# Hybrid attention, convolution, product-key experts and gated embedding layer

A Trainium2 kernel in Tile, and a series of changes to it. Each change is traced through the code, then its result is given.

The kernel normalises 512 tokens of width 1024, projects them with three float32r matmuls per product, runs four differential attention heads unit by unit, and adds a 31-tap convolution branch before the output projection. Top-16 routing then picks expert pairs: tokens 0 to 383 use dense gate tables with `up` and `down`, and the last 128 tokens use gathered rows in `sparse`. TensorE writes `bank` and `bank2` tiles in PSUM, and ScalarE and VectorE evacuate them, while GpSimd takes some subtractions, part of `rsqrt` and the indirect DMAs. Pools open and close on the left and right of SBUF as phases change. Tile orders all engines from the accesses to each tile, gives out slots per tag, and frees a tile after its accessors.

## The inputs

The reference program's inputs, by name, type and shape:

~~~text
x: float32 [1, 512, 1024]
p: float32 [1, 1, 512, 256]
attn_norm_g: float32 [1, 1024]
w_in: float32 [1, 1024, 2560]
lambda_q1: float32 [1, 64]
lambda_k1: float32 [1, 64]
lambda_q2: float32 [1, 64]
lambda_k2: float32 [1, 64]
subln_g: float32 [1, 128]
conv_w: float32 [1, 31, 512]
conv_b: float32 [1, 512]
conv_ln_g: float32 [1, 512]
conv_ln_b: float32 [1, 512]
w_out: float32 [1, 1024, 1024]
ffn_norm_g: float32 [1, 1024]
peer_wq: float32 [1, 1024, 2048]
peer_keys: float32 [1, 2, 128, 128]
peer_u: float32 [1, 16384, 1024]
peer_v: float32 [1, 16384, 1024]
ple_norm_g: float32 [1, 1024]
ple_w_gate: float32 [1, 1024, 1024]
ple_w_proj: float32 [1, 256, 1024]
final_norm_g: float32 [1024]
~~~

## The kernel

This version passes the check below.

~~~python
from contextlib import ExitStack
import numpy as np
import concourse.bass as bass
import concourse.tile as tile
from concourse import mybir
from concourse._compat import with_exitstack
F32 = mybir.dt.float32
F32R = mybir.dt.float32r
BF16 = mybir.dt.bfloat16
F16 = mybir.dt.float16
U32 = mybir.dt.uint32
I32 = mybir.dt.int32
AF = mybir.ActivationFunctionType
OP = mybir.AluOpType
AX = mybir.AxisListType
PSUM = bass.MemoryType.PSUM
S, D = 512, 1024
NT = S // 128
KT = D // 128
H, HD = 4, 64
TAPS = 31
NH, NK, TOPK = 8, 128, 16
HC = 2 * NH
NA = 3
TA = NA * 128
AHEAD = 24
SPILL = 16
GT = 32
NG = TA // GT
GB = 8
NTAP = 0
EMB0, EMBN, TAP0, TAPD = 7, 8, 4, 2
HOUT, EMB, MIX = 1, 6, 2
RATE, LATE = 1.3, 8
EVERY = 3
FIRST, STEP, PU = 12, 2, 34
ACT_EVERY = 4
GS = 16384.0
EPS = 1e-6
LAMBDA_INIT = 0.2
NEG = -3.0e38
class Stop(Exception):
    pass
def f32(ap):
    return ap.bitcast(F32)
@with_exitstack
def hymba_layer(ctx: ExitStack, tc: tile.TileContext, I, out, dbg=None, stop=None):
    nc = tc.nc
    dbg = dbg or {}
    V, A, P, T = nc.vector, nc.scalar, nc.gpsimd, nc.tensor
    def load(dst, src):
        nc.sync.dma_start(dst, src)
    def tap(name, ap):
        if name in dbg:
            nc.sync.dma_start(dbg[name], ap)
    def split(src, hi, lo):
        A.activation(hi, src, AF.Copy)
        V.tensor_tensor(lo, src, f32(hi), op=OP.subtract)
    def mm3(ps, wh, wl, xh, xl, first, last):
        T.matmul(ps, wh, xh, start=first, stop=False)
        T.matmul(ps, wh, xl, start=False, stop=False)
        T.matmul(ps, wl, xh, start=False, stop=last)
    def rsqrt(pool, v, scale, E=V):
        shape = list(v.shape)
        a, y, w = (pool.tile(shape, F32, name="rsq%d" % i, bufs=2) for i in range(3))
        V.tensor_scalar(a, v, scale, EPS, op0=OP.mult, op1=OP.add)
        V.tensor_scalar(w.bitcast(I32), a.bitcast(I32), 1, None, op0=OP.logical_shift_right)
        V.tensor_scalar(y.bitcast(I32), w.bitcast(I32), -1.0, float(0x5F3759DF), op0=OP.mult, op1=OP.add)
        for _ in range(3):
            if shape[1] == 1:
                E.scalar_tensor_tensor(w, y, a, y, op0=OP.mult, op1=OP.mult)
            else:
                E.tensor_tensor(w, y, y, op=OP.mult)
                E.tensor_tensor(w, w, a, op=OP.mult)
            E.tensor_scalar(w, w, -0.5, 1.5, op0=OP.mult, op1=OP.add)
            E.tensor_tensor(y, y, w, op=OP.mult)
        return y
    const = ctx.enter_context(tc.tile_pool(name="const", bufs=1))
    def cload(name, shape, src, pool=None):
        t = (pool or att).tile(shape, F32, name=name)
        load(t, src)
        return t
    psf = tc.alloc_tile_pool(name="psf", bufs=6, space=PSUM)
    def bank():
        return psf.tile([128, 512], F32, name="bank")
    def bank2():
        return psf.tile([128, 512], F32, name="bank2", bufs=2)
    mid = tc.alloc_tile_pool(name="mid", bufs=1)
    cH = mid.tile([128, KT, S], F32R, name="cH")
    cL = mid.tile([128, KT, S], F32R, name="cL")
    cy = mid.tile([128, 4, S], F32, name="cy")
    att = tc.alloc_tile_pool(name="att", bufs=1, side="right")
    inp = tc.alloc_tile_pool(name="inp", bufs=1)
    g1 = cload("g1", [128, KT], I["g1"])
    xTs = []
    for k in range(KT):
        xT = inp.tile([128, S], F32, name="xT", bufs=3)
        load(xT, I["xT"][:, k])
        xTs.append(xT)
    ones = const.tile([128, 128], F32, name="ones")
    V.memset(ones, 1.0)
    eps = const.tile([128, 1], F32, name="eps")
    V.memset(eps, EPS)
    aH = inp.tile([128, KT, S], F32R, name="aH")
    aL = inp.tile([128, KT, S], F32R, name="aL")
    for k in range(KT):
        A.activation(aH[:, k], xTs[k], AF.Identity, scale=g1[:, k:k + 1])
        V.scalar_tensor_tensor(aL[:, k], xTs[k], g1[:, k:k + 1], f32(aH[:, k]), op0=OP.mult, op1=OP.subtract)
    def weight(src, shape):
        raw = inp.tile(shape, F32, name="wraw", bufs=3)
        load(raw, src)
        hi = inp.tile(shape, F32R, name="whi", bufs=2)
        lo = inp.tile(shape, F32R, name="wlo", bufs=2)
        split(raw, hi, lo)
        return hi, lo
    def proj(i):
        hi, lo = weight(I["w_in"][i], [128, KT, 128])
        ps = bank()
        for k in range(KT):
            mm3(ps, hi[:, k], lo[:, k], aH[:, k], aL[:, k], k == 0, k == KT - 1)
        return ps
    PADW = TAPS - 1
    u = mid.tile([128, 4, PADW + S], F32, name="u")
    V.memset(u[:, :, 0:PADW], 0.0)
    qz = att.tile([128, H, 2, S], F32, name="qz")
    for h in range(H):
        P.memset(qz[64:128, h, 0], 0.0)
        P.memset(qz[0:64, h, 1], 0.0)
    kr = att.tile([128, H, S], F32, name="kr")
    vn = att.tile([128, NT, S], F32, name="vn")
    pgs = proj(12 + 4)
    ident = cload("ident", [128, 128], I["ident"], const)
    iota = cload("iota", [128, 128], I["iota"].to_broadcast([128, 128]), const)
    convw = cload("convw", [128, 4, TAPS], I["convw"], mid)
    convb = cload("convb", [128, 4], I["convb"], mid)
    r1 = att.tile([128, S], F32, name="r1")
    ss = att.tile([128, NT, 2], F32, name="ss")
    for t in range(NT):
        for n in range(2):
            xt = inp.tile([128, S], F32, name="xT", bufs=3)
            load(xt, I["x"][t * 128:t * 128 + 128, n * S:n * S + S])
            A.activation(xt, xt, AF.Square, accum_out=ss[:, t, n:n + 1])
    rn = att.tile([128, NT], F32, name="rn")
    V.tensor_tensor(rn, ss[:, :, 0], ss[:, :, 1], op=OP.add)
    rn = rsqrt(att, rn, 1.0 / D)
    rp = bank2()
    for t in range(NT):
        rb = inp.tile([128, 128], F32, name="rb", bufs=2)
        V.tensor_scalar(rb, ones, rn[:, t:t + 1], None, op0=OP.mult)
        T.matmul(rp[:, t * 128:t * 128 + 128], rb, ident, start=True, stop=True)
    A.activation(r1, rp, AF.Copy)
    for ct in range(4):
        pg = pgs if ct == 0 else proj(12 + 4 + ct)
        sg = inp.tile([128, S], F32, name="sg", bufs=2)
        V.tensor_tensor(sg, pg, r1, op=OP.mult)
        A.activation(sg, sg, AF.Sigmoid)
        pv = proj(12 + ct)
        cvr = inp.tile([128, S], F32, name="cvr", bufs=2)
        V.tensor_tensor(cvr, pv, r1, op=OP.mult)
        V.tensor_tensor(u[:, ct, PADW:], cvr, sg, op=OP.mult)
    perm = cload("perm", [128, 128], I["perm"])
    cos = cload("cos", [128, S], I["cos"])
    sin = cload("sin", [128, S], I["sin"])
    cmask = cload("cmask", [128, 128], I["cmask"])
    clng = cload("clng", [128, 4], I["clng"], mid)
    clnb = cload("clnb", [128, 4], I["clnb"], mid)
    subg = cload("subg", [128, 1], I["subg"])
    lams = cload("lams", [128, 4, HD], I["lams"].to_broadcast([128, 4, HD]))
    maskb = att.tile([128, 128], BF16, name="maskb")
    identb = att.tile([128, 128], BF16, name="identb")
    A.activation(maskb, cmask, AF.Copy)
    A.activation(identb, ident, AF.Copy)
    V.tensor_tensor(cos, cos, r1, op=OP.mult)
    V.tensor_tensor(sin, sin, r1, op=OP.mult)
    lp = att.tile([128, 2, HD], F32, name="lp")
    lam = att.tile([128, 4], F32, name="lam")
    V.tensor_tensor(lp, lams[:, 0::2], lams[:, 1::2], op=OP.mult)
    V.tensor_reduce(lam[:, 0:2], lp, axis=AX.X, op=OP.add)
    A.activation(lam[:, 0:2], lam[:, 0:2], AF.Exp)
    V.tensor_tensor(lam[:, 2:3], lam[:, 1:2], lam[:, 0:1], op=OP.subtract)
    V.tensor_scalar(lam[:, 3:4], lam[:, 2:3], -LAMBDA_INIT, None, op0=OP.add)
    nlam = lam[:, 3:4]
    V.tensor_scalar(subg, subg, 1.0 - LAMBDA_INIT, None, op0=OP.mult)
    vps = [bank() for _ in range(NT)]
    for k2 in range(KT // 2):
        hi, lo = weight(I["w_v"][k2], [128, 2, S])
        for j in range(2):
            k = 2 * k2 + j
            for t in range(NT):
                sl = slice(t * 128, t * 128 + 128)
                mm3(vps[t], aH[:, k, sl], aL[:, k, sl], hi[:, j], lo[:, j], k == 0, k == KT - 1)
    for t in range(NT):
        A.activation(vn[:, t], vps[t], AF.Identity, scale=rn[:, t:t + 1])
    def qk(h):
        for isk in range(2):
            ps = proj(4 * isk + h)
            raw = inp.tile([128, S], F32, name="qraw", bufs=2)
            A.activation(raw, ps, AF.Copy, scale=1.0 if isk else HD ** -0.5)
            pp = bank2()
            T.matmul(pp, perm, raw, start=True, stop=True)
            rot = inp.tile([128, S], F32, name="rot", bufs=2)
            V.tensor_tensor(rot, pp, sin, op=OP.mult)
            V.tensor_tensor(raw, raw, cos, op=OP.mult)
            if isk:
                V.tensor_tensor(kr[:, h], raw, rot, op=OP.add)
            else:
                for c in range(2):
                    sl = slice(c * HD, c * HD + HD)
                    V.tensor_tensor(qz[sl, h, c], raw[sl], rot[sl], op=OP.add)
    zz = att.tile([128, H, NT, 5], F32, name="zz")
    obank, un = {}, {}
    def att_scores(h, t):
        W = (t + 1) * 128
        pr = []
        for c in range(2):
            ps = bank()
            T.matmul(ps[:, :W], qz[:, h, c, t * 128:W], kr[:, h, :W], start=True, stop=False)
            T.matmul(ps[:, t * 128:W], identb, maskb, start=False, stop=True)
            nm = att.tile([128, 1], F32, name="nm", bufs=8)
            V.tensor_reduce(nm, ps[:, :W], axis=AX.X, op=OP.max, negate=True)
            p = att.tile([128, S], F32, name="p%d" % c, bufs=MIX + 2)
            A.activation(p[:, :W], ps[:, :W], AF.Exp, bias=nm, accum_out=zz[:, h, t, c:c + 1])
            pr.append(p)
        un[h, t] = pr
    def att_mix(h, t):
        W = (t + 1) * 128
        z = zz[:, h, t]
        pr = un[h, t]
        V.reciprocal(z[:, 2:4], z[:, 0:2])
        V.tensor_scalar(z[:, 4:5], z[:, 3:4], z[:, 0:1], nlam, op0=OP.mult, op1=OP.mult)
        V.scalar_tensor_tensor(pr[0][:, :W], pr[1][:, :W], z[:, 4:5], pr[0][:, :W], op0=OP.mult, op1=OP.add)
        tp = bank()
        for kb in range(t + 1):
            T.transpose(tp[:, kb * 128:kb * 128 + 128], pr[0][:, kb * 128:kb * 128 + 128], ident)
        aT = att.tile([128, S], F32, name="aT", bufs=2)
        A.activation(aT[:, :W], tp[:, :W], AF.Copy)
        un[h, t] = aT
    def att_value(h, t):
        if t == 0:
            obank[h] = bank2()
        aT = un.pop((h, t))
        for kb in range(t + 1):
            T.matmul(obank[h][:, t * 128:t * 128 + 128], aT[:, kb * 128:kb * 128 + 128],
                     vn[:, kb, h * 128:h * 128 + 128], start=kb == 0, stop=kb == t)
        if t == NT - 1:
            sub_norm(h)
    ob = {}
    def sub_norm(h):
        osb = att.tile([128, NT, 128], F32, name="osb", bufs=2)
        of = att.tile([128, NT], F32, name="of", bufs=2)
        for t in range(NT):
            A.activation(osb[:, t], obank[h][:, t * 128:t * 128 + 128], AF.Square, scale=zz[:, h, t, 2:3], accum_out=of[:, t:t + 1])
        of = rsqrt(att, of, 1.0 / 128, P)
        V.tensor_tensor(of, of, zz[:, h, :, 2], op=OP.mult)
        V.tensor_tensor(osb, obank[h].rearrange("p (t v) -> p t v", t=NT), of[:, :, None].to_broadcast([128, NT, 128]), op=OP.mult)
        ob[h] = osb
    def head_out(h):
        tp = bank()
        for t in range(NT):
            T.transpose(tp[:, t * 128:t * 128 + 128], ob[h][:, t], ident)
        A.activation(cH[:, h], tp, AF.Identity, scale=subg)
        V.scalar_tensor_tensor(cL[:, h], tp, subg, f32(cH[:, h]), op0=OP.mult, op1=OP.subtract)
    emb = []
    def embed_load():
        pv, wv = (I[i].rearrange("(k p) n -> p k n", p=128) for i in ("pT", "wp"))
        for src in (pv, wv[:, :, 0:512], wv[:, :, 512:]):
            emb.append(inp.tile([128, KT, 128], F32, name="wraw", bufs=3).rearrange("p (k a) c -> p k (a c)", k=2))
            load(emb[-1], src)
    ed = tc.dram_tile([NT, 128, D], F32, name="e_spill")
    def embed(t, n):
        ps = bank()
        for k in range(2):
            T.matmul(ps, emb[0][:, k, t * 128:t * 128 + 128], emb[1 + n][:, k], start=k == 0, stop=k == 1)
        es = inp.tile([128, S], F32, name="cvr", bufs=2)
        A.activation(es, ps, AF.Copy)
        load(ed[t, :, n * 512:n * 512 + 512], es)
    cps = {}
    def taps(ct):
        if NTAP:
            cps[ct] = bank()
            for j in range(TAPS - NTAP, TAPS):
                dg = inp.tile([128, 128], F32, name="dg", bufs=4)
                A.activation(dg, ident, AF.Copy, scale=convw[:, ct, j:j + 1])
                T.matmul(cps[ct], dg, u[:, ct, j:j + S], start=j == TAPS - NTAP, stop=j == TAPS - 1)
    units = [(h, t) for h in range(H) for t in range(NT)]
    emb_at = list(range(EMB0, EMB0 + EMBN))
    tap_at = list(range(TAP0, TAP0 + 4 * TAPD, TAPD))
    qk(0)
    qk(1)
    for i in range(len(units) + MIX + 1):
        if i < len(units):
            h, t = units[i]
            att_scores(h, t)
            if t == 1 and h + 2 < H:
                qk(h + 2)
        if 0 <= i - MIX < len(units):
            att_mix(*units[i - MIX])
        if 0 <= i - MIX - 1:
            h, t = units[i - MIX - 1]
            att_value(h, t)
            if t == HOUT and h > 0:
                head_out(h - 1)
        if i == EMB:
            embed_load()
        if i in tap_at:
            taps(tap_at.index(i))
        if i in emb_at:
            embed(*divmod(emb_at.index(i), 2))
    for i in range(len(emb_at), 8):
        embed(*divmod(i, 2))
    head_out(H - 1)
    tap("kr", kr)
    tap("vn", vn)
    inp.release()
    att.release()
    wop = tc.alloc_tile_pool(name="wop", bufs=1, reuse_waits="tile")
    woH, woL = [], []
    for k in range(KT):
        raw = wop.tile([128, D], F32, name="woraw", bufs=2)
        load(raw, I["w_out"][k * 128:(k + 1) * 128])
        woH.append(wop.tile([128, D], F32R, name="woH%d" % k))
        woL.append(wop.tile([128, D], F32R, name="woL%d" % k))
        split(raw, woH[k], woL[k])
    for ct in range(4):
        V.tensor_scalar(cy[:, ct], u[:, ct, 0:S], convw[:, ct, 0:1], convb[:, ct:ct + 1], op0=OP.mult, op1=OP.add)
        for j in range(1, TAPS - NTAP):
            V.scalar_tensor_tensor(cy[:, ct], u[:, ct, j:j + S], convw[:, ct, j:j + 1], cy[:, ct], op0=OP.mult, op1=OP.add)
        if NTAP:
            V.tensor_tensor(cy[:, ct], cy[:, ct], cps[ct], op=OP.add)
    tap("cy", cy)
    mean = bank2()
    for ct in range(4):
        T.matmul(mean, ones, cy[:, ct], start=ct == 0, stop=ct == 3)
    mu = wop.tile([128, S], F32, name="mu")
    A.activation(mu, mean, AF.Copy, scale=1.0 / 512)
    var = bank2()
    for ct in range(4):
        V.tensor_tensor(cy[:, ct], cy[:, ct], mu, op=OP.subtract)
        sq = wop.tile([128, S], F32, name="csq", bufs=2)
        A.activation(sq, cy[:, ct], AF.Square)
        T.matmul(var, ones, sq, start=ct == 0, stop=ct == 3)
    A.activation(mu, var, AF.Sqrt, bias=eps, scale=1.0 / 512)
    V.reciprocal(mu, mu)
    for ct in range(4):
        V.tensor_tensor(cy[:, ct], cy[:, ct], mu, op=OP.mult)
        A.activation(cy[:, ct], cy[:, ct], AF.Silu, scale=clng[:, ct:ct + 1], bias=clnb[:, ct:ct + 1])
        split(cy[:, ct], cH[:, H + ct], cL[:, H + ct])
    hd = tc.dram_tile([NT, 128, D], F32, name="h1_spill")
    ad = tc.dram_tile([SPILL, 128, TA], F32, name="a_spill")
    gd = tc.dram_tile([NG, 128, NK, GT], F32, name="g_spill")
    mB = const.tile([128, D], F32, name="mB")
    bidx = const.tile([128, NH * TOPK], U32, name="bidx")
    bgate = const.tile([128, NH * TOPK], F32, name="bgate")
    mhl = tc.alloc_tile_pool(name="mhl", bufs=1, side="right", reuse_waits="tile")
    mTH = mhl.tile([128, KT, S], F32R, name="mTH")
    mTL = mhl.tile([128, KT, S], F32R, name="mTL")
    op = tc.alloc_tile_pool(name="op", bufs=2, reuse_waits="tile")
    fg = op.tile([128, D], F32, name="fg", bufs=1)
    load(fg, I["fg"].to_broadcast([128, D]))
    pss = {}
    def outp(t, n, k0, k1):
        if k0 == 0:
            pss[t, n] = bank()
        sl = slice(t * 128, t * 128 + 128)
        ns = slice(n * 512, n * 512 + 512)
        for k in range(k0, k1):
            mm3(pss[t, n], cH[:, k, sl], cL[:, k, sl], woH[k][:, ns], woL[k][:, ns], k == 0, k == KT - 1)
    ms = {}
    def norm2(t):
        sl = slice(t * 128, t * 128 + 128)
        xt = op.tile([128, D], F32, name="xt")
        load(xt, I["x"][sl])
        h1 = op.tile([128, D], F32, name="h1")
        for n in range(2):
            ns = slice(n * 512, n * 512 + 512)
            V.tensor_tensor(h1[:, ns], pss[t, n], xt[:, ns], op=OP.add)
        load(hd[t], h1)
        rs = op.tile([128, 1], F32, name="rs")
        A.activation(xt, h1, AF.Square, accum_out=rs)
        rs = rsqrt(op, rs, 1.0 / D)
        ms[t] = mB if t == NA else op.tile([128, D], F32, name="m")
        V.scalar_tensor_tensor(ms[t], h1, rs, fg, op0=OP.mult, op1=OP.mult)
    def turn(t):
        sl = slice(t * 128, t * 128 + 128)
        for g in range(2):
            tp = bank2()
            for j in range(4):
                k = 4 * g + j
                T.transpose(tp[:, j * 128:j * 128 + 128], ms[t][:, k * 128:k * 128 + 128], ident)
            tv = tp.rearrange("p (k t) -> p k t", k=4)
            ks = slice(4 * g, 4 * g + 4)
            A.activation(mTH[:, ks, sl], tv, AF.Copy)
            V.tensor_tensor(mTL[:, ks, sl], tv, f32(mTH[:, ks, sl]), op=OP.subtract)
    for k0, k1 in ((0, H - 1), (H - 1, H)):
        for t in range(NA):
            for n in range(2):
                outp(t, n, k0, k1)
    for t in range(NA):
        for n in range(2):
            outp(t, n, H, KT)
        norm2(t)
    tap("cH", f32(cH))
    for n in range(2):
        outp(NA, n, 0, KT)
    for t in range(NA):
        turn(t)
    norm2(NA)
    turn(NA)
    tap("mTH", f32(mTH))
    tap("mTL", f32(mTL))
    tap("mB", mB)
    op.release()
    wop.release()
    mid.release()
    psf.release()
    if stop == "front":
        return mhl.release()
    psu = ctx.enter_context(tc.tile_pool(name="psu", bufs=2, space=PSUM, reuse_waits="tile"))
    psr = tc.alloc_tile_pool(name="psr", bufs=6, space=PSUM, reuse_waits="tile")
    def rbank():
        return psr.tile([128, 512], F32, name="rbank")
    gap = tc.alloc_tile_pool(name="gap", bufs=AHEAD, reuse_waits="tile")
    rbp = tc.alloc_tile_pool(name="rbp", bufs=1, side="right", reuse_waits="tile")
    urp = tc.alloc_tile_pool(name="urp", bufs=2, side="right", reuse_waits="tile")
    rt = tc.alloc_tile_pool(name="rt", bufs=1, reuse_waits="tile")
    wqp = tc.alloc_tile_pool(name="wqp", bufs=2, reuse_waits="tile")
    keysT = wqp.tile([128, 2, NK], F32, name="keysT", bufs=1)
    load(keysT, I["keysT"])
    def store(pool, n):
        return (pool.tile([128, n, NH, 2, TOPK], F32, name="sv"), pool.tile([128, n, NH, 2, TOPK], U32, name="si"),
                pool.tile([128, n, NH, TOPK], F32, name="cs"), pool.tile([128, n, NH, TOPK], U32, name="ci"))
    setA, setB = store(rt, NA), store(rbp, 1)
    sB = rbp.tile([128, NH, 2, NK], F32, name="sB")
    jrep = rbp.tile([128, TOPK, 128], F16, name="jrep")
    A.activation(jrep, iota[:, 0:TOPK, None].to_broadcast([128, TOPK, 128]), AF.Copy)
    ne1 = rt.tile([128, NA, 128], F32, name="ne1")
    e1T = rt.tile([128, NA, 128], F16, name="e1T")
    e2T = rt.tile([128, NA, 128], F16, name="e2T")
    gTH = rt.tile([128, NA, 128], F16, name="gTH")
    gTL = rt.tile([128, NA, 128], F16, name="gTL")
    irep = rt.tile([128, 128, 2], F16, name="irep")
    A.activation(irep, iota[:, :, None].to_broadcast([128, 128, 2]), AF.Copy)
    def top16(src, vals, idx, n):
        scr = rbp.tile([128, 128], F32, name="tscr", bufs=2)
        V.max(vals[:, 0:8], src)
        V.max_index(idx[:, 0:8], vals[:, 0:8], src)
        V.match_replace(scr[:, :n], vals[:, 0:8], src, NEG)
        V.max(vals[:, 8:16], scr[:, :n])
        V.max_index(idx[:, 8:16], vals[:, 8:16], scr[:, :n])
    NC0, NCAND = 4 * TOPK, 4 * TOPK + 12 * 4
    def pairs(st, t, h):
        sv, si, cs, ci = st
        cand = rbp.tile([128, NCAND], F32, name="cand", bufs=2)
        V.tensor_tensor(cand[:, 0:NC0].rearrange("p (a b) -> p a b", a=4), sv[:, t, h, 0, 0:4][:, :, None].to_broadcast([128, 4, TOPK]),
                        sv[:, t, h, 1][:, None, :].to_broadcast([128, 4, TOPK]), op=OP.add)
        V.tensor_tensor(cand[:, NC0:].rearrange("p (a b) -> p a b", a=12), sv[:, t, h, 0, 4:TOPK][:, :, None].to_broadcast([128, 12, 4]),
                        sv[:, t, h, 1, 0:4][:, None, :].to_broadcast([128, 12, 4]), op=OP.add)
        top16(cand, cs[:, t, h], ci[:, t, h], NCAND)
    def decode(st, t):
        sv, si, cs, ci = st
        ef = rbp.tile([128, 3, NH * TOPK], F32, name="ef")
        s16 = rbp.tile([128, 2, TOPK, NH], F16, name="s16")
        V.tensor_copy(s16, si[:, t].rearrange("p h c j -> p c j h"))
        late, fa, fb = (rbp.tile([128, TOPK, NH], F32, name="dc%d" % i) for i in range(3))
        iu = rbp.tile([128, NH, TOPK], U32, name="iu")
        iv = iu.rearrange("p h k -> p k h")
        V.tensor_scalar(late, ci[:, t].rearrange("p h k -> p k h"), float(NC0), None, op0=OP.is_ge)
        for c in range(2):
            if c == 0:
                V.tensor_scalar(iu, ci[:, t], 4, None, op0=OP.logical_shift_right)
                V.tensor_copy(fa, iv)
                V.tensor_scalar(iu, ci[:, t], 2, None, op0=OP.logical_shift_right)
                V.scalar_tensor_tensor(fb, iv, -12.0, fa, op0=OP.add, op1=OP.subtract)
            else:
                V.tensor_scalar(iu, ci[:, t], 15, None, op0=OP.bitwise_and)
                V.tensor_copy(fa, iv)
                V.tensor_scalar(iu, ci[:, t], 3, None, op0=OP.bitwise_and)
                V.tensor_tensor(fb, iv, fa, op=OP.subtract)
            V.tensor_tensor(fb, fb, late, op=OP.mult)
            fi = rbp.tile([128, TOPK, NH], F16, name="fi")
            V.tensor_tensor(fi, fa, fb, op=OP.add)
            eq = rbp.tile([128, TOPK, TOPK, NH], F16, name="eq")
            ev = eq.rearrange("p j k h -> p j (k h)")
            V.tensor_tensor(ev, jrep, fi.rearrange("p k h -> p (k h)")[:, None, :].to_broadcast([128, TOPK, 128]), op=OP.is_equal)
            V.tensor_tensor(eq, eq, s16[:, c][:, :, None, :].to_broadcast([128, TOPK, TOPK, NH]), op=OP.mult)
            for n in (8, 4, 2):
                V.tensor_tensor(ev[:, 0:n], ev[:, 0:n], ev[:, n:2 * n], op=OP.add)
            V.tensor_tensor(ef[:, c], ev[:, 0], ev[:, 1], op=OP.add)
        gt = rbp.tile([128, NH, TOPK], F32, name="gts")
        V.tensor_tensor(gt, cs[:, t], cs[:, t, :, 0:1].to_broadcast([128, NH, TOPK]), op=OP.subtract)
        A.activation(gt, gt, AF.Exp)
        gs = rbp.tile([128, NH], F32, name="gs")
        V.tensor_reduce(gs, gt, axis=AX.X, op=OP.add)
        V.reciprocal(gs, gs)
        V.tensor_tensor(ef[:, 2].rearrange("p (k h) -> p h k", h=NH), gt, gs[:, :, None].to_broadcast([128, NH, TOPK]), op=OP.mult)
        return ef
    def decodeA(t):
        ef = decode(setA, t)
        tp = rbank()
        for c in range(3):
            T.transpose(tp[:, c * 128:c * 128 + 128], ef[:, c], ident)
        A.activation(ne1[:, t], tp[:, 0:128], AF.Copy, scale=-1.0)
        A.activation(e1T[:, t], tp[:, 0:128], AF.Copy)
        A.activation(e2T[:, t], tp[:, 128:256], AF.Copy)
        A.activation(gTH[:, t], tp[:, 256:384], AF.Copy, scale=GS)
        V.scalar_tensor_tensor(gTL[:, t], tp[:, 256:384], GS, gTH[:, t], op0=OP.mult, op1=OP.subtract)
    def routeB():
        for h in range(NH):
            for c in range(2):
                top16(sB[:, h, c], setB[0][:, 0, h, c], setB[1][:, 0, h, c], 128)
            pairs(setB, 0, h)
        ef = decode(setB, 0)
        V.tensor_copy(bgate, ef[:, 2])
        V.scalar_tensor_tensor(ef[:, 0], ef[:, 0], float(NK), ef[:, 1], op0=OP.mult, op1=OP.add)
        V.tensor_copy(bidx, ef[:, 0])
    ga = {}
    spilled = {AHEAD + EVERY * i + EVERY - 1: i for i in range(SPILL)}
    first = list(range(AHEAD)) + list(spilled)
    def up(c):
        raw = urp.tile([128, KT, 128], F32, name="uraw", bufs=3)
        load(raw, I["ut"][c])
        hi = urp.tile([128, KT, 128], F32R, name="uhi")
        lo = urp.tile([128, KT, 128], F32R, name="ulo")
        A.activation(hi, raw, AF.Copy)
        (P if c in first[:PU] else V).tensor_tensor(lo, raw, f32(hi), op=OP.subtract)
        ps = psu.tile([128, 512], F32, name="ups")
        for k in range(KT):
            mm3(ps[:, :TA], hi[:, k], lo[:, k], mTH[:, k, :TA], mTL[:, k, :TA], k == 0, k == KT - 1)
        if c in spilled:
            av = urp.tile([128, TA], F32, name="av")
            A.activation(av, ps[:, :TA], AF.Gelu)
            load(ad[spilled[c]], av)
        else:
            ga[c] = gap.tile([128, TA], F32, name="ga")
            A.activation(ga[c], ps[:, :TA], AF.Gelu)
    for h in range(NH):
        for c in range(2):
            raw = wqp.tile([128, KT, 128], F32, name="qraw", bufs=3)
            load(raw, I["wq"][2 * h + c])
            hi = wqp.tile([128, KT, 128], F32R, name="qhi")
            lo = wqp.tile([128, KT, 128], F32R, name="qlo")
            A.activation(hi, raw, AF.Copy)
            P.tensor_tensor(lo, raw, f32(hi), op=OP.subtract)
            ps = rbank()
            for k in range(KT):
                mm3(ps, hi[:, k], lo[:, k], mTH[:, k], mTL[:, k], k == 0, k == KT - 1)
            qT = wqp.tile([128, S], F32, name="qT")
            A.activation(qT, ps, AF.Copy)
            sp = rbank()
            for t in range(NT):
                T.matmul(sp[:, t * 128:t * 128 + 128], qT[:, t * 128:t * 128 + 128], keysT[:, c], start=True, stop=True)
            A.activation(sB[:, h, c], sp[:, NA * 128:], AF.Copy)
            for t in range(NA):
                top16(sp[:, t * 128:t * 128 + 128], setA[0][:, t, h, c], setA[1][:, t, h, c], 128)
        for t in range(NA):
            pairs(setA, t, h)
    wqp.release()
    gst = tc.alloc_tile_pool(name="gst", bufs=2, reuse_waits="tile")
    for c in first[:FIRST]:
        up(c)
    nu = FIRST
    for t in range(NA):
        decodeA(t)
        for b in range(128 // GT):
            stage = gst.tile([128, NK, GT], F32, name="stage")
            for g in range(GT // GB):
                tk = b * GT + g * GB
                if g % STEP == 0 and nu < len(first):
                    up(first[nu])
                    nu += 1
                sh = [128, GB // 2, 128, 2]
                def pairwise(v):
                    return v[:, t, tk:tk + GB].rearrange("p (g i) -> p g i", i=2)[:, :, None, :].to_broadcast(sh)
                it = irep[:, None].to_broadcast(sh)
                if g % ACT_EVERY == ACT_EVERY - 1:
                    ab = gst.tile([128, GB, 128], F16, name="ab", bufs=1)
                    for j in range(GB):
                        A.activation(ab[:, j], iota, AF.Abs, bias=ne1[:, t, tk + j:tk + j + 1])
                    o1 = gst.tile([128, GB, 128], F16, name="o1a", bufs=1)
                    A.activation(o1, ab, AF.Relu, bias=ones[:, 0:1], scale=-1.0)
                    pick1 = [o1[:, j] for j in range(GB)]
                else:
                    o1 = gst.tile(sh, F16, name="o1v")
                    V.tensor_tensor(o1, it, pairwise(e1T), op=OP.is_equal)
                    pick1 = [o1[:, j // 2, :, j % 2] for j in range(GB)]
                eq = gst.tile(sh, F16, name="eq2", bufs=1)
                o2 = gst.tile([128, 2] + sh[1:], F16, name="o2")
                V.tensor_tensor(eq, it, pairwise(e2T), op=OP.is_equal)
                V.tensor_tensor(o2[:, 0], eq, pairwise(gTH), op=OP.mult)
                V.tensor_tensor(o2[:, 1], eq, pairwise(gTL), op=OP.mult)
                for q in range(GB // 4):
                    gb = rbank()
                    for j in range(4):
                        jj = 4 * q + j
                        for i in range(2):
                            T.matmul(gb[:, j * 128:j * 128 + 128], o2[:, i, jj // 2, :, jj % 2], pick1[jj], start=i == 0, stop=i == 1)
                    t0 = g * GB + 4 * q
                    A.activation(stage[:, :, t0:t0 + 4].rearrange("p e t -> p t e"),
                                 gb.rearrange("p (t e) -> p t e", t=4), AF.Copy, scale=1.0 / GS)
            load(gd[t * (128 // GT) + b], stage)
    gst.release()
    rt.release()
    psr.release()
    psy = tc.alloc_tile_pool(name="psy", bufs=1, space=PSUM, reuse_waits="tile")
    def ahead(c):
        if c in spilled:
            ga[c] = gap.tile([128, TA], F32, name="ga")
            load(ga[c], ad[spilled[c]])
        else:
            up(c)
    for c in first[nu:]:
        up(c)
    routeB()
    tap("bidx", bidx)
    tap("bgate", bgate)
    gp = tc.alloc_tile_pool(name="gp", bufs=1, reuse_waits="tile")
    ex = tc.alloc_tile_pool(name="ex", bufs=2, reuse_waits="tile")
    xr = tc.alloc_tile_pool(name="xr", bufs=2, reuse_waits="tile")
    y = [[psy.tile([128, 512], F32, name="y%d%d" % (t, n)) for n in range(2)] for t in range(NA)]
    ba = gp.tile([128, NH * TOPK], F32, name="ba")
    bh = gp.tile([128, NH * TOPK], F32, name="bh")
    acc = gp.tile([128, D], F32, name="acc")
    gt = {}
    def down_prep(c):
        if c % 4 == 0:
            gt[c // 4] = xr.tile([128, NG, 4, GT], F32, name="gt")
            load(gt[c // 4], gd[:, :, c:c + 4, :].rearrange("g p c t -> p g c t"))
        raw = xr.tile([128, D], F32, name="vraw", bufs=3)
        load(raw, I["v"][c * 128:c * 128 + 128])
        hi = ex.tile([128, D], F32R, name="vhi")
        lo = ex.tile([128, D], F32R, name="vlo")
        split(raw, hi, lo)
        hf = xr.tile([128, TA], F32, name="hf")
        hH = ex.tile([128, TA], F32R, name="hH")
        hL = ex.tile([128, TA], F32R, name="hL")
        V.tensor_tensor(hf.rearrange("p (g t) -> p g t", g=NG), ga.pop(c).rearrange("p (g t) -> p g t", g=NG), gt[c // 4][:, :, c % 4], op=OP.mult)
        split(hf, hH, hL)
        return hi, lo, hH, hL
    def down(c, t, hi, lo, hH, hL):
        sl = slice(t * 128, t * 128 + 128)
        for w, x, l in ((hH, hi, False), (hH, lo, False), (hL, hi, True)):
            for n in range(2):
                T.matmul(y[t][n], w[:, sl], x[:, n * 512:n * 512 + 512], start=c == 0 and w is hH and x is hi,
                         stop=c == NK - 1 and l)
    def new_row():
        return gp.tile([128, D], F32, name="row", bufs=4)
    def sparse(i):
        j = i % 128
        row = new_row()
        P.indirect_dma_start(out=row, out_offset=None, in_=I["u"] if i < 128 else I["v"],
                             in_offset=bass.IndirectOffsetOnAxis(ap=bidx[:, j:j + 1], axis=0))
        if i < 128:
            scr = gp.tile([128, D], F32, name="scr")
            tc.keep_in_program_order(V.scalar_tensor_tensor(scr, row, 1.0, mB, op0=OP.mult, op1=OP.mult, accum_out=ba[:, j:j + 1]))
            if j % 32 == 31:
                js = slice(j - 31, j + 1)
                A.activation(bh[:, js], ba[:, js], AF.Gelu)
                V.tensor_tensor(bh[:, js], bh[:, js], bgate[:, js], op=OP.mult)
        elif j == 0:
            V.tensor_scalar(acc, row, bh[:, 0:1], None, op0=OP.mult)
        else:
            tc.keep_in_program_order(V.scalar_tensor_tensor(acc, row, bh[:, j:j + 1], acc, op0=OP.mult, op1=OP.add))
    def ple(t, h2, pool, pbank):
        n_ = pool.tile([128, D], F32, name="n", bufs=1)
        rs = gp.tile([128, 3], F32, name="rs2", bufs=2)
        A.activation(n_, h2, AF.Square, accum_out=rs[:, 0:1])
        V.scalar_tensor_tensor(n_, h2, rsqrt(gp, rs[:, 0:1], 1.0 / D), pg, op0=OP.mult, op1=OP.mult)
        yield
        nH, nL = (pool.tile([128, KT, 128], F32R, name=i) for i in ("nH", "nL"))
        for g in range(2):
            tp = pbank()
            for j in range(4):
                k = 4 * g + j
                T.transpose(tp[:, j * 128:j * 128 + 128], n_[:, k * 128:k * 128 + 128], ident)
            split(tp.rearrange("p (k t) -> p k t", k=4), nH[:, 4 * g:4 * g + 4], nL[:, 4 * g:4 * g + 4])
        et = pool.tile([128, D], F32, name="et", bufs=1)
        load(et, ed[t])
        yield
        for n in range(2):
            ns = slice(n * 512, n * 512 + 512)
            gps = pbank()
            for k in range(KT):
                mm3(gps, nH[:, k], nL[:, k], wgH[:, k, ns], wgL[:, k, ns], k == 0, k == KT - 1)
            sg = pool.tile([128, 512], F32, name="sg", bufs=1)
            A.activation(sg, gps, AF.Sigmoid)
            V.tensor_tensor(sg, sg, et[:, ns], op=OP.mult)
            V.tensor_tensor(h2[:, ns], h2[:, ns], sg, op=OP.add)
            A.activation(et[:, ns], h2[:, ns], AF.Square, accum_out=rs[:, 1 + n:2 + n])
            yield
        V.tensor_tensor(rs[:, 1:2], rs[:, 1:2], rs[:, 2:3], op=OP.add)
        inv = rsqrt(gp, rs[:, 1:2], 1.0 / D)
        for n in range(2):
            ns = slice(n * 512, n * 512 + 512)
            V.scalar_tensor_tensor(h2[:, ns], h2[:, ns], inv, fin[:, ns], op0=OP.mult, op1=OP.mult)
            load(out[t * 128:t * 128 + 128, ns], h2[:, ns])
        yield
    nxt = 0
    NU = NK - AHEAD
    def sched(c):
        return RATE * (c + 1 + sum(n not in spilled for n in range(AHEAD, AHEAD + min(c + 1, NU)))) - LATE
    def ups():
        return psu.tile([128, 512], F32, name="ups")
    h2 = [None] * NT
    for c in range(NK):
        if c < NU:
            ahead(AHEAD + c)
        parts = down_prep(c)
        if c < NK - 2:
            for t in range(NA):
                down(c, t, *parts)
        elif c == NK - 2:
            last = parts
        while nxt < 256 and nxt < sched(c):
            sparse(nxt)
            nxt += 1
        if c == NU - 1:
            urp.release()
            rbp.release()
            mhl.release()
            tw = tc.alloc_tile_pool(name="tw", bufs=1, side="right", reuse_waits="tile")
            wgH = tw.tile([128, KT, D], F32R, name="wgH")
            wgL = tw.tile([128, KT, D], F32R, name="wgL")
            pg = tw.tile([128, D], F32, name="pg")
            load(pg, I["pg"].to_broadcast([128, D]))
            fin = tw.tile([128, D], F32, name="fin")
            load(fin, I["fin"].to_broadcast([128, D]))
        if NU <= c < NU + 2 * KT and (c - NU) % 2 == 0:
            k = (c - NU) // 2
            raw = tw.tile([128, D], F32, name="et")
            load(raw, I["wg"][k * 128:(k + 1) * 128])
            split(raw, wgH[:, k], wgL[:, k])
        if c == NU + 12:
            assert nxt == 256
            h1 = new_row()
            load(h1, hd[NA])
            V.tensor_tensor(acc, acc, h1, op=OP.add)
            tap("h2_3", acc)
            gB = ple(NA, acc, tw, ups)
            next(gB)
            for t in range(NA):
                h2[t] = new_row()
                load(h2[t], hd[t])
        if c == NU + 14:
            next(gB)
    xr.release()
    tl = tc.alloc_tile_pool(name="tl", bufs=2, reuse_waits="tile")
    gens = []
    for t in range(NA):
        down(NK - 2, t, *last)
        down(NK - 1, t, *parts)
        for n in range(2):
            ns = slice(n * 512, n * 512 + 512)
            V.tensor_tensor(h2[t][:, ns], h2[t][:, ns], y[t][n], op=OP.add)
        tap("h2_%d" % t, h2[t])
        gens.append(ple(t, h2[t], tl, ups))
    next(gens[0])
    for g in gB:
        pass
    for i in range(11):
        for t in range(NA):
            if i >= 2 * t:
                next(gens[t], None)
    tl.release()
    ex.release()
    gp.release()
    psy.release()
    gap.release()
    tw.release()
def _arrays(a):
    c = np.ascontiguousarray
    w = a["w_in"][0].reshape(KT, 128, 2560)
    t = {
        "x": c(a["x"][0]),
        "xT": c(a["x"][0].T.reshape(KT, 128, S).transpose(1, 0, 2)),
        "w_in": c(w.reshape(KT, 128, 20, 128).transpose(2, 1, 0, 3)),
        "w_v": c(w[:, :, 1024:1536].reshape(KT // 2, 2, 128, S).transpose(0, 2, 1, 3)),
        "g1": c(a["attn_norm_g"][0].reshape(KT, 128).T),
        "lams": c(np.stack([a["lambda_q1"][0], a["lambda_k1"][0], a["lambda_q2"][0], a["lambda_k2"][0]])[None]),
        "subg": c(a["subln_g"][0][:, None]),
        "convw": c(a["conv_w"][0].T.reshape(4, 128, TAPS).transpose(1, 0, 2)),
        "convb": c(a["conv_b"][0].reshape(4, 128).T),
        "clng": c(a["conv_ln_g"][0].reshape(4, 128).T),
        "clnb": c(a["conv_ln_b"][0].reshape(4, 128).T),
        "w_out": c(a["w_out"][0]),
        "fg": c(a["ffn_norm_g"]),
        "wq": c(a["peer_wq"][0].reshape(KT, 128, HC, 128).transpose(2, 1, 0, 3)),
        "keysT": c(a["peer_keys"][0].transpose(2, 0, 1)),
        "u": c(a["peer_u"][0]),
        "ut": c(a["peer_u"][0].reshape(NK, 128, KT, 128).transpose(0, 3, 2, 1)),
        "v": c(a["peer_v"][0]),
        "pg": c(a["ple_norm_g"]),
        "wg": c(a["ple_w_gate"][0]),
        "wp": c(a["ple_w_proj"][0]),
        "pT": c(a["p"][0, 0].T),
        "fin": c(a["final_norm_g"][None]),
    }
    f = np.float32
    inv = (f(1.0) / f(10000.0) ** (np.arange(32, dtype=f) * f(2.0) / f(HD))).astype(f)
    ang = np.arange(S, dtype=f)[:, None] * inv[None]
    cs, sn = np.cos(ang).T.astype(f), np.sin(ang).T.astype(f)
    t["cos"] = c(np.concatenate([cs] * 4))
    t["sin"] = c(np.concatenate([-sn, sn] * 2))
    i = np.arange(128)
    t["perm"] = (i[:, None] == (i[None] ^ 32)).astype(f)
    t["ident"] = np.eye(128, dtype=f)
    t["iota"] = i[None].astype(f)
    t["cmask"] = np.where(i[None] <= i[:, None], f(0), f(NEG)).astype(f)
    return t
def kernel(**inputs):
    import concourse.bacc as bacc
    from concourse.bass_utils import run_bass_kernel_spmd
    nc = bacc.Bacc("TRN2", target_bir_lowering=False, num_devices=1)
    arrays = _arrays({k: np.asarray(v) for k, v in inputs.items()})
    I = {k: nc.dram_tensor("in_%s" % k, v.shape, F32, kind="ExternalInput").ap() for k, v in arrays.items()}
    out = nc.dram_tensor("out_0_dram", (S, D), F32, kind="ExternalOutput").ap()
    with tile.TileContext(nc) as tc:
        hymba_layer(tc, I, out)
    r = run_bass_kernel_spmd(nc, [{"in_%s" % k: v for k, v in arrays.items()}], core_ids=[0])
    return r.results[0]["out_0_dram"].reshape(1, S, D)
~~~

## The check

Each version is built for the chip and then run in the instruction-level simulator with its race detector on. The run must end, and the outputs must be finite and agree with the reference within bounds. A version can fail by a data race (a PSUM bank conflict among them), a semaphore race, a deadlock, NaN or inf, wrong values, a read of memory that it has not written, or a refusal by the build. The simulator fills memory that was never written with NaN and refuses most reads of bytes that still belong to an earlier tile. Tile gives a tile its slot at its first write; tiles of one tag take their slots in the order in which the code first writes them, while other ready work may be reordered; a deadlock over slots is found when the kernel is built.

## Change 1, to the kernel above

~~~diff
--- before.py
+++ after.py
@@ -28,9 +28,7 @@
 GT = 32
 NG = TA // GT
 GB = 8
-NTAP = 0
-EMB0, EMBN, TAP0, TAPD = 7, 8, 4, 2
-HOUT, EMB, MIX = 1, 6, 2
+HOUT, EMB, MIX = 3, 6, 1
 RATE, LATE = 1.3, 8
 EVERY = 3
 FIRST, STEP, PU = 12, 2, 34
@@ -120,7 +118,7 @@
             mm3(ps, hi[:, k], lo[:, k], aH[:, k], aL[:, k], k == 0, k == KT - 1)
         return ps
     PADW = TAPS - 1
-    u = mid.tile([128, 4, PADW + S], F32, name="u")
+    u = att.tile([128, 4, PADW + S], F32, name="u")
     V.memset(u[:, :, 0:PADW], 0.0)
     qz = att.tile([128, H, 2, S], F32, name="qz")
     for h in range(H):
@@ -131,8 +129,8 @@
     pgs = proj(12 + 4)
     ident = cload("ident", [128, 128], I["ident"], const)
     iota = cload("iota", [128, 128], I["iota"].to_broadcast([128, 128]), const)
-    convw = cload("convw", [128, 4, TAPS], I["convw"], mid)
-    convb = cload("convb", [128, 4], I["convb"], mid)
+    convw = cload("convw", [128, 4, TAPS], I["convw"])
+    convb = cload("convb", [128, 4], I["convb"])
     r1 = att.tile([128, S], F32, name="r1")
     ss = att.tile([128, NT, 2], F32, name="ss")
     for t in range(NT):
@@ -162,8 +160,8 @@
     cos = cload("cos", [128, S], I["cos"])
     sin = cload("sin", [128, S], I["sin"])
     cmask = cload("cmask", [128, 128], I["cmask"])
-    clng = cload("clng", [128, 4], I["clng"], mid)
-    clnb = cload("clnb", [128, 4], I["clnb"], mid)
+    clng = cload("clng", [128, 4], I["clng"])
+    clnb = cload("clnb", [128, 4], I["clnb"])
     subg = cload("subg", [128, 1], I["subg"])
     lams = cload("lams", [128, 4, HD], I["lams"].to_broadcast([128, 4, HD]))
     maskb = att.tile([128, 128], BF16, name="maskb")
@@ -274,17 +272,7 @@
         es = inp.tile([128, S], F32, name="cvr", bufs=2)
         A.activation(es, ps, AF.Copy)
         load(ed[t, :, n * 512:n * 512 + 512], es)
-    cps = {}
-    def taps(ct):
-        if NTAP:
-            cps[ct] = bank()
-            for j in range(TAPS - NTAP, TAPS):
-                dg = inp.tile([128, 128], F32, name="dg", bufs=4)
-                A.activation(dg, ident, AF.Copy, scale=convw[:, ct, j:j + 1])
-                T.matmul(cps[ct], dg, u[:, ct, j:j + S], start=j == TAPS - NTAP, stop=j == TAPS - 1)
     units = [(h, t) for h in range(H) for t in range(NT)]
-    emb_at = list(range(EMB0, EMB0 + EMBN))
-    tap_at = list(range(TAP0, TAP0 + 4 * TAPD, TAPD))
     qk(0)
     qk(1)
     for i in range(len(units) + MIX + 1):
@@ -302,32 +290,25 @@
                 head_out(h - 1)
         if i == EMB:
             embed_load()
-        if i in tap_at:
-            taps(tap_at.index(i))
-        if i in emb_at:
-            embed(*divmod(emb_at.index(i), 2))
-    for i in range(len(emb_at), 8):
-        embed(*divmod(i, 2))
+        if EMB < i <= EMB + 8:
+            embed(*divmod(i - EMB - 1, 2))
     head_out(H - 1)
+    for ct in range(4):
+        V.tensor_scalar(cy[:, ct], u[:, ct, 0:S], convw[:, ct, 0:1], convb[:, ct:ct + 1], op0=OP.mult, op1=OP.add)
+        for j in range(1, TAPS):
+            V.scalar_tensor_tensor(cy[:, ct], u[:, ct, j:j + S], convw[:, ct, j:j + 1], cy[:, ct], op0=OP.mult, op1=OP.add)
     tap("kr", kr)
     tap("vn", vn)
+    tap("cy", cy)
     inp.release()
     att.release()
     wop = tc.alloc_tile_pool(name="wop", bufs=1, reuse_waits="tile")
-    woH, woL = [], []
+    woH = wop.tile([128, KT, D], F32R, name="woH")
+    woL = wop.tile([128, KT, D], F32R, name="woL")
     for k in range(KT):
         raw = wop.tile([128, D], F32, name="woraw", bufs=2)
         load(raw, I["w_out"][k * 128:(k + 1) * 128])
-        woH.append(wop.tile([128, D], F32R, name="woH%d" % k))
-        woL.append(wop.tile([128, D], F32R, name="woL%d" % k))
-        split(raw, woH[k], woL[k])
-    for ct in range(4):
-        V.tensor_scalar(cy[:, ct], u[:, ct, 0:S], convw[:, ct, 0:1], convb[:, ct:ct + 1], op0=OP.mult, op1=OP.add)
-        for j in range(1, TAPS - NTAP):
-            V.scalar_tensor_tensor(cy[:, ct], u[:, ct, j:j + S], convw[:, ct, j:j + 1], cy[:, ct], op0=OP.mult, op1=OP.add)
-        if NTAP:
-            V.tensor_tensor(cy[:, ct], cy[:, ct], cps[ct], op=OP.add)
-    tap("cy", cy)
+        split(raw, woH[:, k], woL[:, k])
     mean = bank2()
     for ct in range(4):
         T.matmul(mean, ones, cy[:, ct], start=ct == 0, stop=ct == 3)
@@ -364,7 +345,7 @@
         sl = slice(t * 128, t * 128 + 128)
         ns = slice(n * 512, n * 512 + 512)
         for k in range(k0, k1):
-            mm3(pss[t, n], cH[:, k, sl], cL[:, k, sl], woH[k][:, ns], woL[k][:, ns], k == 0, k == KT - 1)
+            mm3(pss[t, n], cH[:, k, sl], cL[:, k, sl], woH[:, k, ns], woL[:, k, ns], k == 0, k == KT - 1)
     ms = {}
     def norm2(t):
         sl = slice(t * 128, t * 128 + 128)
@@ -391,10 +372,9 @@
             ks = slice(4 * g, 4 * g + 4)
             A.activation(mTH[:, ks, sl], tv, AF.Copy)
             V.tensor_tensor(mTL[:, ks, sl], tv, f32(mTH[:, ks, sl]), op=OP.subtract)
-    for k0, k1 in ((0, H - 1), (H - 1, H)):
-        for t in range(NA):
-            for n in range(2):
-                outp(t, n, k0, k1)
+    for t in range(NA):
+        for n in range(2):
+            outp(t, n, 0, H)
     for t in range(NA):
         for n in range(2):
             outp(t, n, H, KT)
~~~

The change moves `u`, `convw`, `convb`, `clng` and `clnb` into `att`, runs the convolution before that pool's release, merges the `woH` and `woL` tiles, and retimes the attention loop. Two things are to be checked: whether `clng` and `clnb` still hold their values when the `AF.Silu` activation reads them after `att.release()`, and whether the two `osb` slots suffice with `head_out(h - 1)` following `sub_norm(h)`.

`clng` and `clnb` are loaded once into `att`, and no later line writes them. Their last readers are the four `AF.Silu` activations, traced after `att.release()`; Tile frees a tile only after all its accessors, these four included. One pool opens between the release and those reads: `wop`, on the left, with 8 + 32 + 32 + 2 + 4 = 78 KiB above about 47 KiB of `const` and `mid`. `att` takes about 71 KiB from the right. That makes 196 of the roughly 208 KiB usable by the Trainium skill's page "SBUF — State Buffer", so nothing on the way to the Silu needs bytes of `att`. `mhl` and `op` open later with `reuse_waits="tile"`, and any of their tiles that lies on the bytes of `clng` or `clnb` waits for the reads. The values hold.

With `HOUT` at 3, `att_value(h, 3)` runs `sub_norm(h)`, which writes one `osb`, and then `head_out(h - 1)` reads the older one. The order is norm 0, norm 1, out 0, norm 2, out 1, norm 3, out 2, out 3. Two are live at the peak, and `sub_norm(2)` takes a slot whose last reader, `head_out(0)`, is already issued and waits on no new `osb`.

Verdict: it passes the check.

Result: the version passed the check.

## Change 2, to the kernel above

This one passes the check and is taken as given; a later change starts from it.

~~~diff
--- before.py
+++ after.py
@@ -28,8 +28,6 @@
 GT = 32
 NG = TA // GT
 GB = 8
-NTAP = 0
-EMB0, EMBN, TAP0, TAPD = 7, 8, 4, 2
 HOUT, EMB, MIX = 1, 6, 2
 RATE, LATE = 1.3, 8
 EVERY = 3
@@ -274,17 +272,7 @@
         es = inp.tile([128, S], F32, name="cvr", bufs=2)
         A.activation(es, ps, AF.Copy)
         load(ed[t, :, n * 512:n * 512 + 512], es)
-    cps = {}
-    def taps(ct):
-        if NTAP:
-            cps[ct] = bank()
-            for j in range(TAPS - NTAP, TAPS):
-                dg = inp.tile([128, 128], F32, name="dg", bufs=4)
-                A.activation(dg, ident, AF.Copy, scale=convw[:, ct, j:j + 1])
-                T.matmul(cps[ct], dg, u[:, ct, j:j + S], start=j == TAPS - NTAP, stop=j == TAPS - 1)
     units = [(h, t) for h in range(H) for t in range(NT)]
-    emb_at = list(range(EMB0, EMB0 + EMBN))
-    tap_at = list(range(TAP0, TAP0 + 4 * TAPD, TAPD))
     qk(0)
     qk(1)
     for i in range(len(units) + MIX + 1):
@@ -302,12 +290,8 @@
                 head_out(h - 1)
         if i == EMB:
             embed_load()
-        if i in tap_at:
-            taps(tap_at.index(i))
-        if i in emb_at:
-            embed(*divmod(emb_at.index(i), 2))
-    for i in range(len(emb_at), 8):
-        embed(*divmod(i, 2))
+        if EMB < i <= EMB + 8:
+            embed(*divmod(i - EMB - 1, 2))
     head_out(H - 1)
     tap("kr", kr)
     tap("vn", vn)
@@ -323,10 +307,8 @@
         split(raw, woH[k], woL[k])
     for ct in range(4):
         V.tensor_scalar(cy[:, ct], u[:, ct, 0:S], convw[:, ct, 0:1], convb[:, ct:ct + 1], op0=OP.mult, op1=OP.add)
-        for j in range(1, TAPS - NTAP):
+        for j in range(1, TAPS):
             V.scalar_tensor_tensor(cy[:, ct], u[:, ct, j:j + S], convw[:, ct, j:j + 1], cy[:, ct], op0=OP.mult, op1=OP.add)
-        if NTAP:
-            V.tensor_tensor(cy[:, ct], cy[:, ct], cps[ct], op=OP.add)
     tap("cy", cy)
     mean = bank2()
     for ct in range(4):
~~~

## Change 3, on top of change 1

~~~diff
--- before.py
+++ after.py
@@ -28,7 +28,7 @@
 GT = 32
 NG = TA // GT
 GB = 8
-HOUT, EMB, MIX = 3, 6, 1
+HOUT, EMB = 3, 6
 RATE, LATE = 1.3, 8
 EVERY = 3
 FIRST, STEP, PU = 12, 2, 34
@@ -61,9 +61,9 @@
     def rsqrt(pool, v, scale, E=V):
         shape = list(v.shape)
         a, y, w = (pool.tile(shape, F32, name="rsq%d" % i, bufs=2) for i in range(3))
-        V.tensor_scalar(a, v, scale, EPS, op0=OP.mult, op1=OP.add)
-        V.tensor_scalar(w.bitcast(I32), a.bitcast(I32), 1, None, op0=OP.logical_shift_right)
-        V.tensor_scalar(y.bitcast(I32), w.bitcast(I32), -1.0, float(0x5F3759DF), op0=OP.mult, op1=OP.add)
+        E.tensor_scalar(a, v, scale, EPS, op0=OP.mult, op1=OP.add)
+        E.tensor_scalar(w.bitcast(I32), a.bitcast(I32), 1, None, op0=OP.logical_shift_right)
+        E.tensor_scalar(y.bitcast(I32), w.bitcast(I32), -1.0, float(0x5F3759DF), op0=OP.mult, op1=OP.add)
         for _ in range(3):
             if shape[1] == 1:
                 E.scalar_tensor_tensor(w, y, a, y, op0=OP.mult, op1=OP.mult)
@@ -214,9 +214,9 @@
             ps = bank()
             T.matmul(ps[:, :W], qz[:, h, c, t * 128:W], kr[:, h, :W], start=True, stop=False)
             T.matmul(ps[:, t * 128:W], identb, maskb, start=False, stop=True)
-            nm = att.tile([128, 1], F32, name="nm", bufs=8)
+            nm = att.tile([128, 1], F32, name="nm", bufs=6)
             V.tensor_reduce(nm, ps[:, :W], axis=AX.X, op=OP.max, negate=True)
-            p = att.tile([128, S], F32, name="p%d" % c, bufs=MIX + 2)
+            p = att.tile([128, S], F32, name="p%d" % c, bufs=3)
             A.activation(p[:, :W], ps[:, :W], AF.Exp, bias=nm, accum_out=zz[:, h, t, c:c + 1])
             pr.append(p)
         un[h, t] = pr
@@ -275,19 +275,18 @@
     units = [(h, t) for h in range(H) for t in range(NT)]
     qk(0)
     qk(1)
-    for i in range(len(units) + MIX + 1):
+    for i in range(len(units) + 2):
         if i < len(units):
             h, t = units[i]
             att_scores(h, t)
             if t == 1 and h + 2 < H:
                 qk(h + 2)
-        if 0 <= i - MIX < len(units):
-            att_mix(*units[i - MIX])
-        if 0 <= i - MIX - 1:
-            h, t = units[i - MIX - 1]
-            att_value(h, t)
-            if t == HOUT and h > 0:
-                head_out(h - 1)
+        if 0 <= i - 1 < len(units):
+            att_mix(*units[i - 1])
+        if 0 <= i - 2:
+            att_value(*units[i - 2])
+            if units[i - 2][1] == HOUT and units[i - 2][0] > 0:
+                head_out(units[i - 2][0] - 1)
         if i == EMB:
             embed_load()
         if EMB < i <= EMB + 8:
~~~

The change runs the first three steps of `rsqrt` on engine `E`, writes the `MIX` lag as literals, and cuts `nm` to six slots. Two things are to be checked: whether GpSimd accepts the I32 shift and the `0x5F3759DF` step in `sub_norm` and gives a valid seed, and whether six `nm` and three `p0`/`p1` slots cover every tile live across `att_scores` and `att_mix`.

In `sub_norm`, `of = rsqrt(att, of, 1.0 / 128, P)` passes `nc.gpsimd` as `E`; every other call keeps the default `V`. The first moved step is `op0=OP.mult, op1=OP.add`, which the Pool engine's `tensor_scalar` has. The second is `E.tensor_scalar(w.bitcast(I32), a.bitcast(I32), 1, None, op0=OP.logical_shift_right)`. That engine's `tensor_scalar` set holds add, subtract, multiply, minimum, maximum and equality and order comparisons; in `tensor_scalar`, shifts and the other bit operations run on VectorE only. `sub_norm(0)` is traced from `att_value(0, 3)` at `i` = 5, the first call with `P`, and there the build refuses the shift. The `0x5F3759DF` step stands one line further down and is not reached in this call, so no seed is formed on GpSimd.

`att_scores` writes two `nm` tiles per unit, and the only reader of each is the `AF.Exp` of the same call, so six slots span three units. A `p0` or `p1` lives from its `AF.Exp` until `att_mix` one trip later: two of three slots. The literals give 16 + 2 = 18 trips, which reach the last unit. These slots suffice, but the kernel is not built.

Verdict: the build refuses it.

Result: the version was refused by the build.

~~~text
AssertionError: tensor_scalar on nc.gpsimd: op0=logical_shift_right and op1=bypass must each be one of bypass, add, subtract, mult, max, min, is_equal, is_gt, is_ge, is_le, is_lt, the Pool engine's TENSOR_SCALAR op set (neuron-cc: NCC_IXCG966 "Instruction engine check failed (Pool)"; a bit-vector op pair is a Vector-engine-only form there, NCC_IBIR766). not_equal and the bit-vector ops run on nc.vector.tensor_scalar; divide, pow, mod and abs_max on neither engine's tensor_scalar
  line 287, in hymba_layer: att_value(*units[i - 2])
  line 244, in att_value: sub_norm(h)
  line 251, in sub_norm: of = rsqrt(att, of, 1.0 / 128, P)
  line 65, in rsqrt: E.tensor_scalar(w.bitcast(I32), a.bitcast(I32), 1, None, op0=OP.logical_shift_right)
~~~

## Change 4, on top of change 2

~~~diff
--- before.py
+++ after.py
@@ -28,6 +28,7 @@
 GT = 32
 NG = TA // GT
 GB = 8
+WRAW, EARLY = 3, 4
 HOUT, EMB, MIX = 1, 6, 2
 RATE, LATE = 1.3, 8
 EVERY = 3
@@ -99,13 +100,12 @@
     V.memset(ones, 1.0)
     eps = const.tile([128, 1], F32, name="eps")
     V.memset(eps, EPS)
-    aH = inp.tile([128, KT, S], F32R, name="aH")
-    aL = inp.tile([128, KT, S], F32R, name="aL")
+    aH, aL = ([inp.tile([128, S], F32R, name="aw", bufs=2 * KT) for _ in range(KT)] for _ in range(2))
     for k in range(KT):
-        A.activation(aH[:, k], xTs[k], AF.Identity, scale=g1[:, k:k + 1])
-        V.scalar_tensor_tensor(aL[:, k], xTs[k], g1[:, k:k + 1], f32(aH[:, k]), op0=OP.mult, op1=OP.subtract)
+        A.activation(aH[k], xTs[k], AF.Identity, scale=g1[:, k:k + 1])
+        V.scalar_tensor_tensor(aL[k], xTs[k], g1[:, k:k + 1], f32(aH[k]), op0=OP.mult, op1=OP.subtract)
     def weight(src, shape):
-        raw = inp.tile(shape, F32, name="wraw", bufs=3)
+        raw = inp.tile(shape, F32, name="wraw", bufs=WRAW)
         load(raw, src)
         hi = inp.tile(shape, F32R, name="whi", bufs=2)
         lo = inp.tile(shape, F32R, name="wlo", bufs=2)
@@ -115,7 +115,7 @@
         hi, lo = weight(I["w_in"][i], [128, KT, 128])
         ps = bank()
         for k in range(KT):
-            mm3(ps, hi[:, k], lo[:, k], aH[:, k], aL[:, k], k == 0, k == KT - 1)
+            mm3(ps, hi[:, k], lo[:, k], aH[k], aL[k], k == 0, k == KT - 1)
         return ps
     PADW = TAPS - 1
     u = mid.tile([128, 4, PADW + S], F32, name="u")
@@ -186,7 +186,7 @@
             k = 2 * k2 + j
             for t in range(NT):
                 sl = slice(t * 128, t * 128 + 128)
-                mm3(vps[t], aH[:, k, sl], aL[:, k, sl], hi[:, j], lo[:, j], k == 0, k == KT - 1)
+                mm3(vps[t], aH[k][:, sl], aL[k][:, sl], hi[:, j], lo[:, j], k == 0, k == KT - 1)
     for t in range(NT):
         A.activation(vn[:, t], vps[t], AF.Identity, scale=rn[:, t:t + 1])
     def qk(h):
@@ -262,7 +262,7 @@
     def embed_load():
         pv, wv = (I[i].rearrange("(k p) n -> p k n", p=128) for i in ("pT", "wp"))
         for src in (pv, wv[:, :, 0:512], wv[:, :, 512:]):
-            emb.append(inp.tile([128, KT, 128], F32, name="wraw", bufs=3).rearrange("p (k a) c -> p k (a c)", k=2))
+            emb.append(inp.tile([128, KT, 128], F32, name="wraw", bufs=WRAW).rearrange("p (k a) c -> p k (a c)", k=2))
             load(emb[-1], src)
     ed = tc.dram_tile([NT, 128, D], F32, name="e_spill")
     def embed(t, n):
@@ -272,6 +272,7 @@
         es = inp.tile([128, S], F32, name="cvr", bufs=2)
         A.activation(es, ps, AF.Copy)
         load(ed[t, :, n * 512:n * 512 + 512], es)
+    groups = [(t, n) for t in range(NA) for n in range(2)]
     units = [(h, t) for h in range(H) for t in range(NT)]
     qk(0)
     qk(1)
@@ -292,19 +293,39 @@
             embed_load()
         if EMB < i <= EMB + 8:
             embed(*divmod(i - EMB - 1, 2))
+    woH, woL, pss = [], [], {}
+    def outp(t, n, k0, k1):
+        if k0 == 0:
+            pss[t, n] = bank()
+        sl = slice(t * 128, t * 128 + 128)
+        for k in range(k0, k1):
+            mm3(pss[t, n], cH[:, k, sl], cL[:, k, sl], woH[k][n], woL[k][n], k == 0, k == KT - 1)
+    for k in range(H):
+        raw = inp.tile([128, KT, 128], F32, name="wraw", bufs=WRAW)
+        load(raw, I["w_out"][k * 128:(k + 1) * 128].rearrange("p (k n) -> p k n", k=KT))
+        for l in (woH, woL):
+            l.append([inp.tile([128, S], F32R, name="aw", bufs=2 * KT) for _ in range(2)])
+        for n in range(2):
+            split(raw.rearrange("p k n -> p (k n)")[:, n * 512:n * 512 + 512], woH[k][n], woL[k][n])
+    for t, n in groups[:EARLY]:
+        outp(t, n, 0, H - 1)
     head_out(H - 1)
+    for t, n in groups[EARLY:]:
+        outp(t, n, 0, H - 1)
+    for t, n in groups:
+        outp(t, n, H - 1, H)
     tap("kr", kr)
     tap("vn", vn)
     inp.release()
     att.release()
     wop = tc.alloc_tile_pool(name="wop", bufs=1, reuse_waits="tile")
-    woH, woL = [], []
-    for k in range(KT):
+    for k in range(H, KT):
         raw = wop.tile([128, D], F32, name="woraw", bufs=2)
         load(raw, I["w_out"][k * 128:(k + 1) * 128])
-        woH.append(wop.tile([128, D], F32R, name="woH%d" % k))
-        woL.append(wop.tile([128, D], F32R, name="woL%d" % k))
-        split(raw, woH[k], woL[k])
+        hl = [wop.tile([128, D], F32R, name="wo%d%d" % (i, k)) for i in range(2)]
+        split(raw, *hl)
+        for l, w in zip((woH, woL), hl):
+            l.append([w[:, 0:512], w[:, 512:]])
     for ct in range(4):
         V.tensor_scalar(cy[:, ct], u[:, ct, 0:S], convw[:, ct, 0:1], convb[:, ct:ct + 1], op0=OP.mult, op1=OP.add)
         for j in range(1, TAPS):
@@ -339,14 +360,6 @@
     op = tc.alloc_tile_pool(name="op", bufs=2, reuse_waits="tile")
     fg = op.tile([128, D], F32, name="fg", bufs=1)
     load(fg, I["fg"].to_broadcast([128, D]))
-    pss = {}
-    def outp(t, n, k0, k1):
-        if k0 == 0:
-            pss[t, n] = bank()
-        sl = slice(t * 128, t * 128 + 128)
-        ns = slice(n * 512, n * 512 + 512)
-        for k in range(k0, k1):
-            mm3(pss[t, n], cH[:, k, sl], cL[:, k, sl], woH[k][:, ns], woL[k][:, ns], k == 0, k == KT - 1)
     ms = {}
     def norm2(t):
         sl = slice(t * 128, t * 128 + 128)
@@ -373,10 +386,6 @@
             ks = slice(4 * g, 4 * g + 4)
             A.activation(mTH[:, ks, sl], tv, AF.Copy)
             V.tensor_tensor(mTL[:, ks, sl], tv, f32(mTH[:, ks, sl]), op=OP.subtract)
-    for k0, k1 in ((0, H - 1), (H - 1, H)):
-        for t in range(NA):
-            for n in range(2):
-                outp(t, n, k0, k1)
     for t in range(NA):
         for n in range(2):
             outp(t, n, H, KT)
~~~

The change splits `aH` and `aL` into `aw` tiles, reuses those slots for the first four `w_out` blocks, and starts `outp` before the last `head_out`. Two things are to be checked: whether six `bank` slots serve six open `pss` groups plus the `tp` of `head_out(H - 1)` without a deadlock, and whether every `aH`/`aL` read precedes the `woH`/`woL` write that takes its slot.

`groups[:EARLY]` opens four `pss` banks. The `tp` of `head_out(H - 1)` is a fifth, freed once its activation and the `cL` subtraction have read it, and `groups[EARLY:]` opens two more. Six slots serve this stretch; afterwards all six are `pss` banks, held until `norm2` reads them. The last `aH` and `aL` reads are in `qk(3)`, traced at `i` = 5, and the sixteen `woH`/`woL` tiles are written after the loop, so that reuse is in order.

Those sixteen tiles lie in `inp`, yet `outp(NA, n, 0, KT)` reads them after `inp.release()`. With its tags laid out in the order of the code, `inp` begins with 6 KiB of `xT` and 32 KiB of `aw`; `wop`, 46 KiB, takes the same place, so its tiles wait for the `aw` readers.

The circle closes. `outp(NA, 0, 0, KT)` needs a seventh bank. The first comes free when `norm2(0)` has read, which needs `outp(0, n, H, KT)`, which needs `woH[4]` to `woH[7]` in `wop`. Their bytes need the `aw` tiles freed, and that needs `outp(NA, n, 0, KT)`. The build deadlocks on `bank`.

Verdict: it deadlocks.

Result: the version deadlocked.

~~~text
DeadlockException: Deadlock detected!
Tile bank_2024 (needed by I-2025, InstMatmult from kernel.py::59) is waiting for a slot of tag 'bank' (without tag= or offset=, a tile's tag is its name) of pool 'psf' (bufs=6); all of that tag's slots are held by bank_1581, bank_1591, bank_1601, bank_1611, bank_1628, bank_1638.
If the tiles on a line above must be live at the same time, raise bufs= for their tag or give some of them another tag.
  line 807, in kernel: with tile.TileContext(nc) as tc:
~~~
